# A change to a kernel

A Trainium2 kernel in raw Bass. Each change is traced through the code before it is run; then its result is given, and at the end why.

## The inputs

From the reference program:

~~~python
D_MODEL = 1024
BATCH = 1
SEQ = 256
DEPTH = 1
CHUNK = 64
D_MIX = D_MODEL
GM_GROUPS = 8
GM_GROUP_DIM = 64
GM_WIDTH = GM_GROUPS * GM_GROUP_DIM
GM_BLOCK = 128
DN_HEADS = 4
DN_HEAD_DIM = 128
DN_WIDTH = DN_HEADS * DN_HEAD_DIM
DN_CONV = 4
D_IN = 2 * GM_WIDTH + 4 * DN_WIDTH + 2 * DN_HEADS
D_FF = 2816
EPS = 1e-6
DEPTH_2 = 2
HEAD_DIM = 64
FOX_HEADS = 8
FOX_WIDTH = FOX_HEADS * HEAD_DIM
POOL_GROUPS = 4
POOL_WINDOWS = (2, 4, 8, 16)
POOL_WIDTH = D_MODEL - FOX_WIDTH
POOL_GROUP_DIM = POOL_WIDTH // POOL_GROUPS
Q_BLOCK = 128
IN_COLS = 4 * FOX_WIDTH + FOX_HEADS + POOL_WIDTH
SPLITS = (FOX_WIDTH, 2 * FOX_WIDTH, 3 * FOX_WIDTH, 4 * FOX_WIDTH, 4 * FOX_WIDTH + FOX_HEADS)
RWKV_HEADS = D_MODEL // HEAD_DIM
DECAY_LORA = 64
AAA_LORA = 64
MV_LORA = 32
GATE_LORA = 160
D_FF_2 = -(-(8 * D_MODEL) // (3 * 256)) * 256
RMS_EPS = 1e-6
GN_EPS = 64e-5
N_EVEN = (DEPTH_2 + 1) // 2
N_ODD = DEPTH_2 // 2
_drawn_inputs = setup_inputs
def setup_inputs(seed=0):
    out = dict(first_inputs(seed))
    for name, value in second_inputs(seed + 1).items():
        if name != "x":
            out[name + "_2"] = value
    return out
def setup_inputs(seed=0):
    import zlib
    import numpy as np
    out = dict(_drawn_inputs(seed))
    spreads = {}
    factors = {'gm_ln_b': 6.432,
     'hy_q_gain_2': 4.054,
     'hy_k_gain_2': 4.273,
     'rw_k_k_2': 6.054,
     'rw_ln_b_2': 6.831}
    for name, (base, spread) in spreads.items():
        noise = np.random.default_rng([zlib.crc32(name.encode()), seed]).standard_normal(out[name].shape)
        drawn = base * np.exp(spread * noise) if base else spread * noise
        out[name] = __import__('jax').numpy.asarray(drawn.astype(out[name].dtype))
    for name, factor in factors.items():
        out[name] = (out[name] * factor).astype(out[name].dtype)
    return out
~~~

## The kernel

This version passes the check below. Parts that the changes do not touch are left out, as marked.

~~~python
import itertools
from contextlib import ExitStack
import numpy as np
import concourse.bass as bass
from concourse import mybir
P = 128
TOK = 256
TT = TOK // P
D = 1024
KT = D // P
FF = 2816
GROUPS = FF // 256
# ... lines 13 to 110 left out
        at[name] = n
        cols.append(np.asarray(m).astype(np.float32))
        n += m.shape[1]
    at["zero_causal"] = n
    n += P
    at["causal"] = n
    cols.append(np.zeros((P, P), np.float32))
    cols.append(np.where(i > j, np.float32(-1e30), np.float32(0)).astype(np.float32))
    n += P
    at["pool"] = n
    t = np.arange(16)
    pool = np.concatenate([1.0 / np.minimum(t + 1, w) for w in (2, 4, 8, 16)]).astype(np.float32)
    cols.append(np.broadcast_to(pool, (P, 64)))
    n += 64
    at["restart"] = n
    cols.append(np.broadcast_to((np.arange(TOK) % 64 != 0).astype(np.float32), (P, TOK)))
    n += TOK
    return np.ascontiguousarray(np.concatenate(cols, 1)), at
CONSTS, CONST_AT = shape_constants()
VEC = [("ffn1_norm", 8), ("mix_norm", 8), ("ffn2_norm", 8), ("mix_norm_2a", 8), ("ffn_norm_2a", 8),
       ("mix_norm_2b", 8), ("ffn_norm_2b", 8), ("conv", 48), ("pool_scale", 4), ("q_gain", 1), ("k_gain", 1),
       ("mu", 48), ("w0", 8), ("a0", 8), ("k_k", 8), ("k_a", 8), ("r_k", 8), ("ln_w", 8), ("ln_b", 8), ("final_norm", 8), ("fox_gain", 8)]
VEC_AT = {}
_n = 0
for _name, _w in VEC:
    VEC_AT[_name] = _n
    _n += _w
VEC_COLS = _n
def lay_out_vectors(a):
    cm = lambda v: v.reshape(-1, P).T
    twice = lambda v: np.concatenate([v, v]).reshape(1, P).T
    parts = [cm(a["ffn1_norm"][0]), cm(a["mix_norm"][0]), cm(a["ffn2_norm"][0]), cm(a["mix_norm_2"][0]),
             cm(a["ffn_norm_2"][0]), cm(a["mix_norm_2"][1]), cm(a["ffn_norm_2"][1]),
             np.concatenate([cm(a["dn_conv_w"][0, k]) for k in range(4)], 1),
             cm(a["hy_pool_scale_2"][0]), twice(a["hy_q_gain_2"][0]), twice(a["hy_k_gain_2"][0]),
             np.concatenate([cm(a["rw_mu_2"][0, k]) for k in range(6)], 1),
             cm(a["rw_w0_2"][0]), cm(a["rw_a0_2"][0]), cm(a["rw_k_k_2"][0]), cm(a["rw_k_a_2"][0]),
             cm(a["rw_r_k_2"][0]), cm(a["rw_ln_w_2"][0]), cm(a["rw_ln_b_2"][0]), cm(a["final_norm"]),
             np.zeros((P, 8), np.float32)]
    return np.ascontiguousarray(np.concatenate(parts, 1))
def build(nc, stream, consts, vectors, x_in, rows, kept_x, out):
    names = stream_plan(STAGES)
    CH = {name: c for c, name in enumerate(names)}
    NCH = len(names)
    PLAIN = {c for name, c in CH.items()
             if name[0] in ("w_in", "rw") and name not in MIX1_SPLIT + RWKV_SPLIT or name in (("lora", 0, 0), ("lora", 0, 1))}
    used_after = {("rw", 0, 4): CH[("rw", 0, 5)] - 0.5, ("lora", 0, 2): CH[("rw", 0, 11)] + 0.5, **{("w_out", 0, j): CH[("w_in", 0, 1)] + 0.1 * (j + 1) for j in range(3)}}
    use_order = sorted(range(NCH), key=lambda c: used_after.get(names[c], c))
    USE = {c: place for place, c in enumerate(use_order)}
    SLOT = {c: c % SPLIT for c in range(NCH)}
    for j in range(3):
        SLOT[CH[("w_out", 0, j)]] = (CH[("w_out", 0, 3)] + j) % SPLIT
    for name, free in zip(MIX1_SPLIT, (0, 2, 1, 2)):
        SLOT[CH[name]] = (CH[("w_out", 0, 3)] + free) % SPLIT
    SLOT[CH[("rw", 0, 7)]] = SLOT[CH[("rw", 0, 4)]]
    LOWS = list(itertools.accumulate(int(c not in PLAIN) for c in range(NCH)))
    ctx = ExitStack()
    with ctx:
        def sb(name, shape, dt=F32):
            return ctx.enter_context(nc.sbuf_tensor(name, shape, dt))
        def sem(name):
            return ctx.enter_context(nc.semaphore(name))
        raw = sb("raw", [P, RAW, CHUNK_COLS])
        whi = sb("whi", [P, SPLIT, CHUNK_COLS], F32R)
        wlo = sb("wlo", [P, SPLIT, CHUNK_COLS], F32R)
        ahi = sb("ahi", [P, 2, 2, TOK], F32R)
        alo = sb("alo", [P, 2, 2, TOK], F32R)
        x = sb("x", [P, TT, D])
        con = sb("con", [P, CONSTS.shape[1]])
        vec = sb("vec", [P, VEC_COLS])
        stat = sb("stat", [P, 64])
        H_AT = 23040
        MORE_AT = H_AT + 2 * KT * TOK
        ARENA = MORE_AT + 3072
        with ExitStack() as below:
            f_both = below.enter_context(nc.sbuf_tensor("f_both", [P, 2, KT, TOK], F32R))
            f_hi, f_lo = f_both[:, 0, :, :], f_both[:, 1, :, :]
            below.enter_context(nc.sbuf_tensor("below_keys", [P, KT * TOK], F32))
            key_hi = below.enter_context(nc.sbuf_tensor("key_hi", [P, KT, TOK], F32R))
            key_lo = below.enter_context(nc.sbuf_tensor("key_lo", [P, KT, TOK], F32R))
# ... lines 191 to 196 stand in the diff
            return con[:, CONST_AT[name]:CONST_AT[name] + n]
        def area(at, *shape):
            n = int(np.prod(shape))
            assert at + n <= ARENA, (at, shape)
            v = arena[:, at:at + n]
            if len(shape) == 2:
                v = v.rearrange("p (a b) -> p a b", a=shape[0])
            if len(shape) == 3:
                v = v.rearrange("p (a b c) -> p a b c", a=shape[0], b=shape[1])
            return v
        xn = area(0, TT, D)
        fin = area(20480, D)
        diagonal = area(8192, TT, P)
        R = area(8448, TOK)
        junk = area(6144, TT, D)
        sg = area(4096, 2, 512)
        act = area(5120, 2, 512)
        idle = area(9728, 256)
        aside = area(8704, 1024).rearrange("p (g a n) -> p g a n", g=2, a=2)
        S = {}
        def s(name):
            if name not in S:
                S[name] = sem(name)
            return S[name]
        raw_loaded = [sem(f"raw_loaded{i}") for i in range(RAW)]
        for n in ("high_made", "low_made", "chunk_used", "const_loaded", "x_loaded", "stored",
                  "x_ready", "rms_squares", "rms_root", "rms_scale", "rows_scaled", "turned", "h_high", "h_low",
                  "act_step", "dve_step", "eps_ready"):
            s(n)
        x_ready = S["x_ready"]
        high_made, low_made, chunk_used = S["high_made"], S["low_made"], S["chunk_used"]
        STEPS_DONE = {}
        class Steps:
            def __init__(self, eng, name):
                self.eng, self.sem, self.n = eng, s(name), STEPS_DONE.get(name, 0)
                self.name = name
            def __call__(self, ins):
                ins.then_inc(self.sem, 1)
                self.n += 1
                STEPS_DONE[self.name] = self.n
                self.eng.wait_ge(self.sem, self.n)
        def eight_columns(chunk):
            return chunk.rearrange("p (k n) -> p k n", k=KT)[:, :, 0:8]
        def high(eng, c, i=None):
            loaded, slot = 16 * (c // RAW + 1), SLOT[c]
            used = max((USE[b] + 1 for b in range(c) if SLOT[b] == slot and b not in PLAIN), default=0)
            eng.wait_ge(raw_loaded[c % RAW], loaded if i is None else loaded + 32 * i)
            if used > 0:
                eng.wait_ge(chunk_used, used if i is None else used + 6 * i)
            if names[c] == FOX_NARROW:
                nc.scalar.activation(eight_columns(whi[:, slot, :]), eight_columns(raw[:, c % RAW, :]), ACT.Copy).then_inc(high_made, 1)
            else:
                nc.scalar.activation(whi[:, slot, :], raw[:, c % RAW, :], ACT.Copy).then_inc(high_made, 1)
        x_base = {}
        for stage_, st_ in enumerate(STAGES):
            kind_ = {"mix1": "w_out", "fox": "hy_w_out", "rwkv": "rw_o"}.get(st_[0])
            if kind_:
                x_base[kind_] = 4 * stage_
        norm_of = {st_: n_ for n_, st_ in enumerate([st_ for st_ in STAGES if st_[0] != "rms"])}
        class Highs:
            def __init__(self, eng):
                self.eng, self.next = eng, 0
            def upto(self, c):
                while self.next <= min(c, NCH - 1):
                    if self.next not in PLAIN:
                        high(self.eng, self.next)
                    self.next += 1
        def three_passes(out, w_hi, w_lo, h_hi, h_lo, weights_stand, start, stop, skip=False):
            if weights_stand:
                nc.tensor.matmul(out, w_hi, h_hi, start=start, stop=False, skip_group_check=skip)
                nc.tensor.matmul(out, w_hi, h_lo, start=False, stop=False, skip_group_check=skip)
                return nc.tensor.matmul(out, w_lo, h_hi, start=False, stop=stop, skip_group_check=skip)
            nc.tensor.matmul(out, h_hi, w_hi, start=start, stop=False, skip_group_check=skip)
            nc.tensor.matmul(out, h_hi, w_lo, start=False, stop=False, skip_group_check=skip)
            return nc.tensor.matmul(out, h_lo, w_hi, start=False, stop=stop, skip_group_check=skip)
        GATE_BANKS, UP_BANKS = (0, 1), (2, 3)
        def ffn_tile(slot, bank, k, j):
            w = (slice(None), slot, slice(k * 256 + j * P, k * 256 + j * P + P))
            nc.tensor.matmul(psum[:, bank, :].rearrange("p (a n) -> p a n", a=2), whi[w], f_both[:, :, k, :], start=k == 0, stop=False,
                             skip_group_check=True)
            return nc.tensor.matmul(psum[:, bank, 0:TOK], wlo[w], f_hi[:, k, :], start=False, stop=k == KT - 1, skip_group_check=True)
# ... lines 278 to 2938 left out
~~~

## The check

Each version is built for the chip and then run in the instruction-level simulator with its race detector on. The run must end, and the outputs must be finite and agree with the reference within bounds. A version can fail by a data race, a semaphore race, a deadlock, NaN or inf, wrong values, a read of memory that it has not written, or a refusal by the build. The simulator fills memory that was never written with NaN and refuses most reads of bytes that still belong to an earlier tile.

## Change 1, to the kernel above

~~~diff
--- before.py
+++ after.py
@@ -191,6 +191,7 @@
             below.enter_context(nc.sbuf_tensor("between", [P, H_AT - 5 * KT * TOK], F32))
             hhi = below.enter_context(nc.sbuf_tensor("hhi", [P, KT, TOK], F32R))
             hlo = below.enter_context(nc.sbuf_tensor("hlo", [P, KT, TOK], F32R))
+        spare = sb("spare", [P, 1024])
         arena = sb("arena", [P, ARENA])
         psum = ctx.enter_context(nc.psum_tensor("psum", [P, 8, 512], F32))
         def const(name, n=P):
~~~

### Trace

1. The diff has one hunk. It adds `spare = sb("spare", [P, 1024])` after the `below` stack closes and before `arena = sb("arena", [P, ARENA])`. It adds 1024 fp32, or 4096 bytes, on every partition. No semaphore, wait, instruction, PSUM bank or index changes, and no printed line reads or writes `spare`.

2. Where does `spare` land? `with ExitStack() as below:` frees its tensors on exit, and the next allocation reuses their bytes. Offsets in fp32 from the base of that region: `f_both` 0..4096, `below_keys` 4096..6144, `key_hi` 6144..8192, `key_lo` 8192..10240, and `between` 12800 wide up to 23040. `hhi` is 23040..25088 and `hlo` 25088..27136. The name `H_AT = 23040` agrees with the offset of `hhi`, so `arena` was laid exactly over these tensors.

3. After the change `spare` takes 0..1024 and `arena` starts at 1024. Arena offset `a` now stands on physical offset `a + 1024`. The handles `hhi`, `hlo`, `f_both`, `key_hi` and `key_lo` keep their old bytes.

4. Consequences for printed areas: `xn = area(0, TT, D)` moves from 0..2048 to 1024..3072. It now covers half of `f_hi` and half of `f_lo`, where it used to cover `f_hi` alone. `act` moves from 5120..6144 to 6144..7168, onto `key_hi`. `fin` moves to 21504..22528, still below `hhi`. Any area in arena 22016..23040 would now fall on the first 1024 columns of `hhi`. The stages that use such areas are in the left-out lines, so whether two overlapping ones are live together is not printed.

5. Is there room? Arena: `MORE_AT` = 23040 + 4096 = 27136, and `ARENA` = 30208 fp32, which is 120832 bytes. The new peak is arena plus `spare`, 124928 bytes. The below stack peaks at 108544, so it does not set the peak.

6. The other tensors, per partition: `ahi` and `alo` are 4096 bytes each, `x` is 8192, and `stat` is 256. `VEC` widths sum to 56 + 48 + 4 + 2 + 48 + 56 + 8 + 8 = 230, so `vec` is 920 bytes. The index `k * 256 + j * P` with k up to 7 needs `CHUNK_COLS` of at least 2048, so one slot is at least 8192 bytes. `SPLIT` is not printed, but the placements `(0, 2, 1, 2)` and `range(3)` suggest 3. That makes `whi` and `wlo` 49152 together.

7. Sum without `raw` and `con`: 120832 + 49152 + 8192 + 8192 + 256 + 920 = 187544. The Trainium skill's SBUF page gives 224 KiB active and about 208 KiB after the descriptor scratch, that is about 212,800 bytes. With `RAW` at 2, `raw` is 16384 and the sum is 203928, which leaves about 8900 for `con`. With `RAW` at 3 the sum is 212120, leaving about 700, less than the printed tail of `con` needs. So 2 fits the passing version if `SPLIT` is 3.

8. How wide is `con`? The printed tail holds `zero_causal` 128, `causal` 128, `pool` 64 and `restart` 256: 576 columns, 2304 bytes. That leaves about 6600. The matrices before it are appended by `n += m.shape[1]`, and their number is left out. At 128 columns each costs 512 bytes. `spare` needs 4096, so only about 2500 bytes remain for them, not quite five full matrices. A kernel with a delta rule, RWKV chunks, norms and transposes plausibly keeps identity, triangular, strict triangular, block and head-sum matrices, six or more.

9. Could the whole 224 KiB be usable? Then 229376 with `RAW` at 4 gives 220312 and much the same, 9064, for `con`. The same margin decides. The exact total cannot be formed from printed lines.

10. If the build accepts it, the shift of step 3 stands. The added line brings no wait, and semaphores placed for the old overlaps do not cover the new ones, so a data race would be the next candidate, with overwritten values behind it.

11. Weighing: the allocator speaks before any instruction runs, and the estimate puts the 4 KiB addition at or over the remaining space. The broken overlay is certain as geometry, but its effect needs unseen lifetimes. The forecast is a refusal by the build for lack of SBUF space, with a data race through the shifted arena as the close second.

Verdict before the run: the build refuses it (chance of passing: 9 in 100).

### Result

The version read memory that it had not written, or went out of bounds.

~~~text
RuntimeError: Attempt to read data for sbuf tensor arena (id: 23) accessed memory that's potentially conflicting with
  - hhi (line 192, 
~~~

## Trying a fix

Step 3 found the displacement: `spare` pushes `arena` up 1024 columns while `hhi`, the handle that the message places at line 192, keeps its bytes. The message is cut after that. The repair must restore `arena` to the base freed by `below`, so `spare` is allocated after it.

~~~diff
--- before.py
+++ after.py
@@ -192,6 +192,6 @@
             hhi = below.enter_context(nc.sbuf_tensor("hhi", [P, KT, TOK], F32R))
             hlo = below.enter_context(nc.sbuf_tensor("hlo", [P, KT, TOK], F32R))
+        arena = sb("arena", [P, ARENA])
         spare = sb("spare", [P, 1024])
-        arena = sb("arena", [P, ARENA])
         psum = ctx.enter_context(nc.psum_tensor("psum", [P, 8, 512], F32))
         def const(name, n=P):
~~~

`arena` again starts where `f_both` starts, so offset 23040 meets `hhi` and every old overlap returns. `spare` lies above `arena`, and no printed line uses it. The sum of the two is unchanged, and the failing version got past the build to a simulated read, so space should suffice. The remaining risk is a left-out later allocation that depends on its address; that is unlikely. Chance of passing: 95 in 100.

The patched version passed the check.

The run confirms that the fault lay in the allocation order and that the build has room for `spare`; the patched version was not run on a chip. The patch cures the fault and gives nothing up: `spare` keeps its 1024 columns and no wait is added. The forecast's remark on later allocations rested on left-out lines. No other printed place needs the mend.

## Why change 1 failed

The deciding rule is in the code: `H_AT` and the `area` offsets hold only if `arena` starts where `f_both` started. Allocating `arena` next after `below` closed protected these lines before the change. The ownership refusal is the simulator's. A chip has no such check. It would likely be harmed, since the moved read can find values that were written through `hhi`, but this was not run. The `arena` read that the message reports is in left-out lines.

The trace in hindsight. Step 4 already had arena 22016..23040 falling "on the first 1024 columns of `hhi`". Step 11 then ranked the shift below a refusal for space.

The fault in the weighing began at step 6, where `SPLIT` 3 and the least `CHUNK_COLS` were assumed. It went on at step 7, where `RAW` 2 was chosen to fit them, and at step 8, where "six or more" matrices was a guess. Step 9 itself said that the total cannot be formed, so no forecast could rest on it. The failing version reached a simulated read, and the patched version holds the same 4096 bytes and passes, so the feared lack of space does not exist.

Step 10 expected "a data race" next and did not weigh the refusal of bytes that belong to an earlier tile, which the check names. Step 4 also stopped at column 23040: after the change, arena columns from `H_AT` start 1024 columns into `hhi` and run on over `hlo`.

To carry over. When an allocation is inserted between a closed scope whose handles stay in use and the tensor laid over its bytes, recompute both bases and compare them with the constants, here `H_AT`, that assume they agree. Do not rank a space total built on guessed sizes above a shift that the printed lines prove.
